# A change to a kernel

A Trainium2 kernel in raw Bass. Each change is traced through the code before it is run; then its result is given, and at the end why.

## The inputs

From the reference program:

~~~python
D_MODEL = 1024
BATCH = 1
SEQ = 256
DEPTH = 2
DEC_BATCH = 8
DEC_SEQ = 8
PAST_LEN = 1024
PAGE_SIZE = 128
HEAD_DIM = 64
N_MIX_HEADS = D_MODEL // HEAD_DIM
A_HEADS = 6
B_HEADS = 5
C_HEADS = N_MIX_HEADS - A_HEADS - B_HEADS
C_DK = 64
C_DV = HEAD_DIM
D_MIX = (A_HEADS + B_HEADS) * HEAD_DIM + C_HEADS * C_DV
D_FF = 2816
MOBA_BLOCK = 256
MOBA_TOPK = 3
MOBA_Q_BLOCK = 16
FOX_Q_BLOCK = 128
HGRN_CHUNK = 64
ROPE_THETA = 10000.0
FOX_BIAS_INIT = 2.0
EPS = 1e-6
NEG_BIG = -1e30
IN_SPLIT_SIZES = (A_HEADS * HEAD_DIM,) * 3 + (B_HEADS * HEAD_DIM,) * 3 + (B_HEADS,) + (C_HEADS * C_DK, C_HEADS * C_DK, C_HEADS * C_DV, C_HEADS * C_DV)
D_IN = sum(IN_SPLIT_SIZES)
kernel_name = 'hymba_moba_fox_hgrn2_macaron_step'
~~~

The reference program's inputs, by name, type and shape:

~~~text
x_prompt: float32 [1, 256, 1024]
x_sample: float32 [8, 8, 1024]
cache_moba_k: float32 [2, 80, 128, 6, 64]
cache_moba_v: float32 [2, 80, 128, 6, 64]
cache_fox_k: float32 [2, 80, 128, 5, 64]
cache_fox_v: float32 [2, 80, 128, 5, 64]
cache_fox_logf: float32 [2, 80, 128, 5]
state_hgrn: float32 [2, 8, 5, 64, 64]
page_table: int32 [8, 8]
norm_ffn1_g: float32 [2, 1024]
ffn1_w_gate: float32 [2, 1024, 2816]
ffn1_w_up: float32 [2, 1024, 2816]
ffn1_w_down: float32 [2, 2816, 1024]
norm_mix_g: float32 [2, 1024]
w_in: float32 [2, 1024, 3397]
fox_f_bias: float32 [2, 5]
hgrn_lb_logits: float32 [2, 320]
hgrn_norm_g: float32 [2, 64]
w_out: float32 [2, 1024, 1024]
norm_ffn2_g: float32 [2, 1024]
ffn2_w_gate: float32 [2, 1024, 2816]
ffn2_w_up: float32 [2, 1024, 2816]
ffn2_w_down: float32 [2, 2816, 1024]
norm_final_g: float32 [1024]
~~~

## The kernel

This version passes the check below. Parts that the changes do not touch are left out, as marked.

~~~python
import itertools
from contextlib import ExitStack
import numpy as np
import concourse.bass as bass
from concourse import mybir
F32 = mybir.dt.float32
F32R = mybir.dt.float32r
I32 = mybir.dt.int32
U32 = mybir.dt.uint32
ALU = mybir.AluOpType
ACT = mybir.ActivationFunctionType
AX = mybir.AxisListType
ds = bass.ds
D, SEQ, DEPTH, DB, DS = 1024, 256, 2, 8, 8
PAST, PAGE = 1024, 128
HD, AH, BH, CH = 64, 6, 5, 5
FF = 2816
NS = DB * DS
NT = SEQ + NS
KT_D = D // 128
FT = FF // 128
NPG = PAST // PAGE
NPOOL = DB * NPG * 5 // 4
BLK = 256
NBLK = PAST // BLK
EPS, NEG = 1e-6, -1e30
SCALE = HD ** -0.5
AW, BW = AH * HD, BH * HD
NH = AH + BH
ROWS = 112
# ... lines 31 to 54 left out
KEY_OUTS, VALUE_OUTS = (0, 2), (1, 3)
# ... lines 56 to 61 left out
GU, DOWN, WIN, WOUT = FT // 2, 6, WIN_CHUNKS // 2, 4
OFF = {"ffn1": 0, "down1": GU, "win": GU + DOWN, "wout": GU + DOWN + WIN,
       "ffn2": GU + DOWN + WIN + WOUT, "down2": 2 * GU + DOWN + WIN + WOUT}
USES = 2 * GU + 2 * DOWN + WIN + WOUT
# ... lines 66 to 89 left out
    half = HD // 2
# ... lines 91 to 127 left out
BLOCKS = DB * NBLK
def ring_units():
    order = []
    for L in range(DEPTH):
# ... lines 132 to 152 left out
END0 = LEVEL0 + 9
RING = 3
# ... lines 155 to 159 left out
    reads, previous, done, last = {}, {}, {}, {}
    for name in ring_units():
        bank, act = ring_bank(*name), read_by_act(name)
# ... lines 163 to 165 left out
        last[bank] = name
# ... lines 167 to 170 left out
        self.eng, self.sem, self.base, self.n = eng, sem, 0, 0
# ... lines 172 to 176 left out
    def link(self, ins):
        self.mark(ins)
        self.catch_up()
# ... lines 180 to 185 left out
def trunk(nc, a, outs):
    ctx = ExitStack()
    with ctx:
        def sb(name, shape, dt=F32, into=ctx):
            return into.enter_context(nc.sbuf_tensor(name, shape, dt))
        def sem(name):
            return ctx.enter_context(nc.semaphore(name))
        X = sb("X", [128, KT_D * NT + 64])
        xt = lambda k: X[:, k * NT:(k + 1) * NT]
        K = sb("K", [128, NC_COLS])
        cst = lambda name: K[:, C[name][0]:C[name][0] + C[name][1]]
# ... lines 197 to 200 left out
        pages = sb("pages", [1, DB * NPG], I32)
# ... lines 202 to 206 left out
        sqsum = sb("sqsum", [128, NT])
        rstd = sb("rstd", [128, NT])
        tmp = [sb(f"tmp{j}", [128, NT]) for j in range(4)]
        with ExitStack() as r8:
            key_pages = sb("key_pages", [128, 4, 768], F32, r8)
            weight_rows = sb("weight_rows", [ROWS, PAST], F32, r8)
        raw = [sb(f"raw{s}", [128, 8, 256]) for s in range(2)]
        with ExitStack() as r9:
            keys_t = [sb(f"keys_t{n}", [128, 12, 128], F32, r9) for n in range(2)]
            weight_cols = sb("weight_cols", [128, 9, ROWS], F32, r9)
        whi, wlo = [sb("whi0", [128, 8, 256], F32R)], [sb("wlo0", [128, 8, 256], F32R)]
        with ExitStack() as r0:
            whi.append(sb("whi1", [128, 8, 256], F32R, r0))
            wlo.append(sb("wlo1", [128, 8, 256], F32R, r0))
        idle = sb("idle", [128, 2 * 8 * 256])
        with ExitStack() as r1:
# ... lines 223 to 234 stand in the diff
        toks = sb("toks", [128, 5 * 384])
        tok = lambda tt: tokp[:, tt, :] if tt < 2 else toks[:, :]
        tokf = sb("tokf", [128, 3, BH])
        with ExitStack() as r6:
            oh = sb("oh", [128, 8, NT], F32R, r6)
            ol = sb("ol", [128, 8, NT], F32R, r6)
# ... lines 241 to 246 stand in the diff
        minus_max = sb("minus_max", [ROWS, DB, NBLK + 1])
        masked_max = sb("masked_max", [ROWS, NBLK + 1])
# ... lines 249 to 252 left out
        page_column = b[0][0:DB * NPG, 0:1 + DEPTH].bitcast(I32)
# ... lines 254 to 268 left out
        past_of = past[:, :].rearrange("p (l h b g) -> p l b g h", l=DEPTH, h=BH, b=DB)
# ... lines 270 to 273 left out
        PS = ctx.enter_context(nc.psum_tensor("PS", [128, 8, 512], F32))
# ... lines 275 to 278 left out
        wout_in = sem("wout_in")
# ... lines 280 to 300 left out
        rows_turned, rows_copied_dve, rows_copied_act = sem("rows_turned"), sem("rows_copied_dve"), sem("rows_copied_act")
        prompt_scores_ready, prompt_probs_ready, prompt_probs_turned, prompt_probs_copied, prompt_out_ready, prompt_out_copied, prompt_max_ready, prompt_exp_ready, prompt_scores_read = (
            sem(n) for n in ("prompt_scores_ready", "prompt_probs_ready", "prompt_probs_turned", "prompt_probs_copied", "prompt_out_ready", "prompt_out_copied",
                             "prompt_max_ready", "prompt_exp_ready", "prompt_scores_read"))
# ... lines 305 to 311 left out
        k_in = [sem(f"k_in{j}") for j in range(4)]
        v_in = [sem(f"v_in{j}") for j in range(NPG)]
        read_act = [sem(f"read_act{j}") for j in range(RING)]
# ... lines 315 to 319 left out
        keys_turned, block_scores_done, block_max_ready, row_max_ready, weights_ready = (
            sem(n) for n in ("keys_turned", "block_scores_done", "block_max_ready", "row_max_ready", "weights_ready"))
        products_cleared, forget_copied = sem("products_cleared"), sem("forget_copied")
        past_in, new_max_ready, new_weights_ready, factors_ready, weights_scaled = (
            sem(n) for n in ("past_in", "new_max_ready", "new_weights_ready", "factors_ready", "weights_scaled"))
# ... lines 325 to 327 left out
            sem(n) for n in ("x_turned", "gains_turned", "gains_ready", "past_logf_turned", "past_sums_ready", "later_pages_ready"))
        past_sums_copied = sem("past_sums_copied")
# ... lines 330 to 336 stand in the diff
        wu = [a["ffn1_w_up"], a["ffn2_w_up"]]
        wd = [a["ffn1_w_down"], a["ffn2_w_down"]]
        gu_v = lambda w: w.rearrange("l (k p) n -> p (l k) n", p=128)
        def tile_done(eng, j, first_ready, n, s, use):
            if j == 0:
                eng.wait_ge(first_ready, n + 1)
            else:
                eng.wait_ge(w_free[s], use + 2)
# ... lines 345 to 347 left out
        def _(sp):
            def fill(s, use, parts):
                sp.wait_ge(split_done[s], use + 1)
                for n, (dst, src) in enumerate(parts):
                    ins = sp.dma_start(dst, src)
                    ins.then_inc(raw_in[s], 16 if len(parts) == 2 else 32)
# ... lines 354 to 357 left out
            def down_chunks(f, L):
                wdv = wd[f].rearrange("l (k p) n -> p (l k) n", p=128)
                with sp.Fori(0, 2) as m:
                    for n in range(6):
                        dp, kk = divmod(n, 3)
                        nk = 8 if kk < 2 else FT - 16
                        fill(n % 2, L * USES + OFF[f"down{f + 1}"] + m * 3 + n // 2,
                             [(raw[n % 2][:, 0:nk, :], wdv[:, ds(L * FT + kk * 8, nk), ds(m * 512 + dp * 256, 256)])])
# ... lines 366 to 376 stand in the diff
                sp.dma_start(x_rows[n], xp[n]).then_inc(x_in[n], 16)
            sp.dma_start(x_rows[2][0:NS, :], a["x_sample"].rearrange("b t d -> (b t) d")).then_inc(x_in[2], 16)
            gu_chunk(0, 0, 0)
            sp.dma_start(pages[:, :], a["page_table"].rearrange("(o b) n -> o (b n)", o=1)).then_inc(page_table_in, 16)
            sp.dma_start(K[:, 128:], a["consts"][:, 128:]).then_inc(tables_in, 16)
            sp.wait_ge(page_table_in, 16)
            for L in range(DEPTH):
# ... lines 384 to 387 left out
                for c in range(WIN_CHUNKS):
                    s = c % 2
                    parts, second = [], None
                    for j in range(min(2, WIN_TILES - 2 * c)):
                        cols, _ = TILES[2 * c + j]
                        w = 128 // len(cols)
                        parts.append((raw[s][:, :, 128 * j:128 * j + w], winv[:, ds(L * 8, 8), cols[0]:cols[0] + w]))
                        if len(cols) == 2:
                            second = raw[s][:, :, 128 * j + 64:128 * j + 128], winv[:, ds(L * 8, 8), cols[1]:cols[1] + 64]
                    fill(s, L * USES + OFF["win"] + c // 2, parts)
                    if second is not None:
# ... lines 399 to 447 stand in the diff
                    nh = 2 - p0 // 64
                    sp.dma_start(outs["hgrn_state_prompt"][ds(L, 1), 0, hs:hs + nh, :, :].rearrange("l h d e -> (l h d) e"),
                                 prompt_state[p0:128, j, :]).then_inc(out_st, 16)
                    sp.dma_start(outs["hgrn_state_sample"][ds(L, 1), :, hs:hs + nh, :, :].rearrange("l b h d e -> (l h d) b e"),
                                 states[p0:128, j, :, :]).then_inc(out_st, 16)
                sp.wait_ge(keys_turned, (L + 1) * BLOCKS * 3)
# ... lines 454 to 459 left out
                for s, w in ((0, wg[0]), (1, wu[0])):
                    fill(s, L * USES + USES, [(raw[s][:, :, :], gu_v(w)[:, ds(nl * 8, 8), 0:256])])
            for n in range(3):
                sp.wait_ge(y_copied_act, n + 1)
                sp.wait_ge(y_copied_dve, n + 1)
                rows = 128 if n < 2 else NS
                r0 = 0 if n < 2 else 128 - NS
                dst = outs["y_prompt"].rearrange("b (n p) d -> (b n) p d", p=128)[n] if n < 2 else \
# ... lines 468 to 474 stand in the diff
        @block.gpsimd
        def _(pool):
# ... lines 477 to 484 left out
            vmv = a["cache_moba_v"].rearrange("l n p h d -> p (l n) (h d)")
            vfv = a["cache_fox_v"].rearrange("l n p h d -> p (l n) (h d)")
            pool.wait_ge(past_sums_copied, 1)
# ... lines 488 to 519 stand in the diff
            def hi(s, use, nk=8, w=256, halves=0):
                act.wait_ge(raw_in[s], (use + 1) * 32)
                if halves:
                    act.wait_ge(second_half_in[s], halves * 16)
                act.wait_ge(w_free[s], use + 1)
                act.activation(whi[s][:, 0:nk, 0:w], raw[s][:, 0:nk, 0:w], ACT.Copy).then_inc(hi_done[s], 1)
            def norm(w):
# ... lines 527 to 530 left out
                act.activation(rstd[:, :], PS[:, 7, 0:NT], ACT.Sqrt, bias=cst("eps"), scale=1.0 / D).then_inc(rms_ready, 1)
# ... lines 532 to 590 left out
            for L in range(DEPTH):
# ... lines 592 to 601 left out
                for c in range(2, WIN_CHUNKS):
# ... lines 603 to 628 left out
                    if c == 13:
                        copy_rows(7)
                        act.wait_ge(lower_bounds_ready, 1)
                        for j in range(3):
                            act.activation(b[0][:, j * NT:(j + 1) * NT], b[3][:, j * NT:(j + 1) * NT], ACT.Ln,
                                           bias=lbt[:, L, j:j + 1], scale=lbt[:, L, 3 + j:4 + j]).then_inc(rec_logf_ready, 1)
# ... lines 635 to 643 left out
                def block_exp(i):
                    q, n = divmod(i, NBLK)
                    Q = L * DB + q
                    act.wait_ge(block_max_ready, Q * NBLK + n + 1)
                    if Q:
                        act.wait_ge(weights_scaled, 5 * (Q - 1) + n + 1)
                        settle(act)
                    act.activation(weight_rows[:, 256 * n:256 * n + 256], PS[0:ROWS, 3 + n % 2, 256 * (n // 2):256 * (n // 2) + 256], ACT.Exp,
                                   bias=minus_max[:, q, n:n + 1], accum_out=exp_sums[:, q, n:n + 1]).then_inc(weights_ready, 1)
                def new_exp(q):
                    if q == 0:
                        act.wait_ge(new_max_ready, L + 1)
                    act.activation(new_row_all[:, q, :], new_row_all[:, q, :], ACT.Exp, bias=minus_max[:, q, NBLK:NBLK + 1],
                                   accum_out=exp_sums[:, q, NBLK:NBLK + 1]).then_inc(new_weights_ready, 1)
                def block_factors(q):
                    Q = L * DB + q
                    act.wait_ge(row_max_ready, Q + 1)
                    if Q:
# ... lines 662 to 668 stand in the diff
                    act.wait_ge(new_weights_ready, Q + 1)
                    act.wait_ge(factors_ready, Q + 1)
                    settle(act)
                    for n in range(NBLK):
                        act.activation(scaled[n], weight_rows[:, 256 * n:256 * n + 256], ACT.Copy, scale=factors[:, n:n + 1]).then_inc(weights_scaled, 1)
                    act.activation(new_scaled, new_row_all[:, q, :], ACT.Copy, scale=factors[:, NBLK:NBLK + 1]).then_inc(weights_scaled, 1)
                def copy_weights(q):
                    Q = L * DB + q
                    bank = ring_bank(L, "weights", q, 0)
                    act.wait_ge(weights_turned, 3 * Q + 1)
                    if Q:
                        act.wait_ge(value_sums_ready, Q)
                    act.activation(weight_cols[:, 0:4, :], PS[:, bank, 0:4 * ROWS].rearrange("p (g c) -> p g c", g=4), ACT.Copy).then_inc(read_act[bank], 1)
                def prompt_exp(h):
                    for t in range(2):
                        act.wait_ge(prompt_max_ready, L * 2 * NH + 2 * h + t + 1)
                        c0, c1 = ((0, 128), (128, 384))[t]
                        act.activation(probs[h % 4][:, c0:c1], probs[h % 4][:, c0:c1], ACT.Exp,
                                       bias=prob_stats[:, 4 * (h % 4) + t:4 * (h % 4) + t + 1],
# ... lines 688 to 693 left out
                def level_exp(l):
# ... lines 695 to 698 left out
                    act.activation(v[..., 0:h], v[..., 0:h], ACT.Exp, scale=-1.0).then_inc(decays_ready, 1)
                def end_exp():
# ... lines 701 to 704 left out
                    act.activation(b[3][:, :], b[3][:, :], ACT.Exp, scale=-1.0).then_inc(decays_ready, 1)
                def copy_cross():
                    act.wait_ge(level_products_ready, L * 9 + 9)
                    act.activation(a_cross[:, 0:2, :], PS[:, 5, 0:256].rearrange("p (h t) -> p h t", h=2), ACT.Copy).then_inc(cross_products_copied, 1)
                    act.activation(a_cross[:, 2:5, :], PS[:, 6, 0:384].rearrange("p (h t) -> p h t", h=3), ACT.Copy).then_inc(cross_products_copied, 1)
# ... lines 710 to 722 stand in the diff
                    act.wait_ge(prompt_out_copied, L * 6 + 6)
                    act.activation(oh[:, :, 0:SEQ], mixed[:, :, 0:SEQ], ACT.Copy).then_inc(out_hi_ready, 1)
                copy_keys(0, 0)
                copy_keys(0, 2)
# ... lines 727 to 733 stand in the diff
                    if i >= 1:
# ... lines 735 to 739 left out
                    if 1 <= i <= NH:
# ... lines 741 to 743 left out
                    if i == END0 - 2:
                        end_exp()
                    if i == END0:
                        copy_cross()
                    if i == END0 + 3:
                        rec_squares()
                    if i == END0 + 7:
# ... lines 751 to 772 stand in the diff
            act.activation(rstd[:, 0:3], PS[:, 6, 0:3], ACT.Sqrt, bias=cst("eps"), scale=1.0 / D).then_inc(rms_ready, 1)
            act.wait_ge(rstd_ready, DEPTH * 3 + 1)
            for tt in range(3):
                r = Y_ROWS[tt]
                act.wait_ge(y_turned, tt + 1)
                act.activation(P[r, tt * 1024:tt * 1024 + 512], PS[r, tt, :], ACT.Copy, scale=rstd[r, tt:tt + 1]).then_inc(y_copied_act, 1)
        @block.vector
        def _(dve):
# ... lines 781 to 785 left out
            def lo(s, use, nk=8, w=256):
                dve.wait_ge(hi_done[s], use + 1)
                dve.tensor_tensor(wlo[s][:, 0:nk, 0:w], raw[s][:, 0:nk, 0:w], whi[s][:, 0:nk, 0:w].bitcast(F32), ALU.subtract).then_inc(split_done[s], 1)
# ... lines 789 to 791 left out
            def low(w, k, hs, ls):
                dve.wait_ge(xh_ready, w * KT_D + k + 1)
                dve.scalar_tensor_tensor(ls[:, k, :], xt(k), gains[:, w * 8 + k:w * 8 + k + 1], hs[:, k, :].bitcast(F32),
                                         ALU.mult, ALU.subtract).then_inc(xl_ready, 1)
# ... lines 796 to 808 stand in the diff
                    if w == DEPTH * 3:
                        if j == 1:
                            square(k)
# ... lines 812 to 818 stand in the diff
                u0 = L * USES + OFF[f"ffn{f + 1}"]
                def gate(i, j):
                    tile_done(dve, j, gate_ready, L * 2 * GU + f * GU + i, 0, u0 + i)
                    dve.tensor_tensor(tmp[j][:, :], PS[:, j, 0:NT], rstd[:, :], ALU.mult).then_inc(gate_scaled, 1)
                def up(i, j):
# ... lines 824 to 826 left out
                    dve.tensor_tensor(tmp[2 + j][:, :], tmp[j][:, :], PS[:, 2 + j, 0:NT], ALU.mult).then_inc(up_used, 1)
# ... lines 828 to 830 left out
                    link(dve.tensor_tensor(tmp[2 + j][:, :], tmp[2 + j][:, :], rstd[:, :], ALU.mult))
                    link(dve.tensor_scalar(hs, t, 1.0, None, ALU.mult))
                    dve.tensor_tensor(ls, t, hs.bitcast(F32), ALU.subtract).then_inc(h_done, 1)
                def gate_up(i):
                    gate(i, 0)
                    gate(i, 1)
                    lo(0, u0 + i + 1)
# ... lines 838 to 844 stand in the diff
                norm(w0)
# ... lines 846 to 919 left out
            for L in range(DEPTH):
# ... lines 921 to 1015 left out
                for t in range(WIN_TILES):
# ... lines 1017 to 1059 left out
                        rec_keys(0)
                    if t % 2 == 1 and t // 2 + 2 < WIN_CHUNKS:
# ... lines 1062 to 1067 stand in the diff
                rec_keys(1)
                def copy_keys(i, u):
                    bank = ring_bank(L, "keys", i, u)
                    dve.wait_ge(keys_turned, (L * BLOCKS + i) * 3 + u + 1)
                    if L * BLOCKS + i >= 2:
                        dve.wait_ge(block_scores_done, L * BLOCKS + i - 1)
# ... lines 1074 to 1103 left out
                def copy_weights(q):
                    Q = L * DB + q
# ... lines 1106 to 1113 left out
                def scale_outputs(q):
                    Q = L * DB + q
# ... lines 1116 to 1120 left out
                def copy_outputs(q):
                    bank = ring_bank(L, "out", q)
                    dve.wait_ge(outputs_turned, L * DB + q + 1)
                    cols = slice(SEQ + DS * q, SEQ + DS * q + DS)
                    half = slice(0, 64), slice(64, 128)
                    every = lambda r, c, n, w: PS[r, bank, c:c + n * w].rearrange("p (j c) -> p j c", c=w)[:, :, 0:DS]
                    ch.mark(dve.tensor_copy(mixed[half[0], 1:5, cols], every(half[0], 0, 4, 32)))
                    ch.mark(dve.tensor_copy(mixed[half[1], 1:5, cols], every(half[1], 8, 4, 32)))
                    ch.mark(dve.tensor_copy(mixed[half[0], 0:6:5, cols], every(half[0], ROWS + 16, 2, 64)))
                    dve.tensor_copy(mixed[half[1], 0, cols], PS[half[1], bank, ROWS + 48:ROWS + 56]).then_inc(read_dve[bank], 1)
                    dve.wait_ge(*was_read(L, "out", q))
                    ch.catch_up()
                    give(outputs_copied)
# ... lines 1134 to 1273 left out
                def prompt_out_lo():
                    dve.wait_ge(out_hi_ready, L * 2 + 1)
                    dve.tensor_tensor(ol[:, :, 0:SEQ], mixed[:, :, 0:SEQ], oh[:, :, 0:SEQ].bitcast(F32), ALU.subtract).then_inc(out_lo_ready, 1)
                for i in range(BLOCKS):
# ... lines 1278 to 1286 left out
                        take_diagonal()
                    if LEVEL0 + 2 <= i <= LEVEL0 + 8:
# ... lines 1289 to 1296 stand in the diff
                        copy_prompt_state()
                    if i == END0 + 4:
                        sample_states()
                    if i + 1 < BLOCKS:
# ... lines 1301 to 1315 left out
                    if i == END0 - 1:
                        end_keys()
                    if i == END0 + 1:
                        spread()
                    if i == END0 + 6:
# ... lines 1321 to 1345 stand in the diff
            dve.reciprocal(rstd[:, 0:3], rstd[:, 0:3]).then_inc(rstd_ready, 1)
            dve.wait_ge(rstd_ready, DEPTH * 3 + 1)
            for tt in range(3):
                r = Y_ROWS[tt]
                dve.wait_ge(y_turned, 3 + tt + 1)
                dve.tensor_scalar(P[r, tt * 1024 + 512:tt * 1024 + 1024], PS[r, 3 + tt, :], rstd[r, tt:tt + 1], None, ALU.mult).then_inc(y_copied_dve, 1)
        @block.tensor
        def _(te):
            ident = cst("ident")
# ... lines 1355 to 1364 left out
            ALLR = slice(0, 128)
# ... lines 1366 to 1370 left out
            def ffn(f, L):
# ... lines 1372 to 1375 left out
                kts = [(k, k, ALLR) for k in range(KT_D)]
# ... lines 1377 to 1395 left out
                def down(m, y_tiles=None):
                    for n in range(6):
# ... lines 1398 to 1401 left out
                        kts = [(k, kk * 8 + k, ALLR) for k in range(8 if kk < 2 else FT - 16)]
# ... lines 1403 to 1450 left out
            for L in range(DEPTH):
# ... lines 1452 to 1535 left out
                def turn_keys(i, u):
                    q, n = divmod(i, NBLK)
                    bank = ring(L, "keys", i, u)
# ... lines 1539 to 1549 stand in the diff
                for u in range(3):
                    turn_keys(0, u)
                turn_rows(14)
                def block_scores(i):
                    q, n = divmod(i, NBLK)
                    Q = L * DB + q
                    for u in range(3):
                        te.wait_ge(*was_read(L, "keys", i, u))
                    if L * BLOCKS + i >= 2:
                        te.wait_ge(weights_ready, L * BLOCKS + i - 1)
# ... lines 1560 to 1566 left out
                def turn_weights(q):
                    Q = L * DB + q
                    for u in range(2):
                        te.wait_ge(weights_scaled, 5 * Q + 2 * u + 2)
# ... lines 1571 to 1575 left out
                    te.wait_ge(weights_scaled, 5 * Q + 5)
                    bank = ring(L, "weights", q, 2)
                    te.transpose(PS[0:NS, bank, 0:ROWS], new_scaled, ident[0:ROWS, 0:ROWS]).then_inc(weights_turned, 1)
                def values(q):
                    Q = L * DB + q
                    for u in range(3):
                        te.wait_ge(*was_read(L, "weights", q, u))
# ... lines 1583 to 1593 stand in the diff
                        te.matmul(PS[groups[g], bank, 0:128], weight_cols[0:NS, NPG, groups[g]], new_value(c)[:, 0:128], start=False, stop=True, skip_group_check=True)
                    for g, (c, to) in enumerate(GROUP_REST):
                        last = te.matmul(PS[groups[g], bank, to:to + 64], weight_cols[0:NS, NPG, groups[g]], new_value(c)[:, 0:64], start=False, stop=True, skip_group_check=True)
# ... lines 1597 to 1627 left out
                def prompt_out(n):
                    pr, hf = divmod(n, 2)
# ... lines 1630 to 1637 left out
                    te.matmul(out[:, 128:256], tok(1)[:, g * 384 + c0:g * 384 + c0 + 64], probs_t[n % 2][:, 256:384], start=False, stop=True,
                              skip_group_check=True).then_inc(prompt_out_ready, 1)
# ... lines 1640 to 1778 left out
                with te.Fori(0, 2) as m:
                    for dp in range(2):
# ... lines 1781 to 1789 stand in the diff
                                last = dense(PS[:, 4 + 2 * dp + j, 0:NT], s, slice(128 * j, 128 * j + 128), (oh, ol), kts, s == 0, s == 1)
                                if j == 1:
                                    last.then_inc(w_free[s], 1)
                                elif s == 1:
# ... lines 1794 to 1823 left out
~~~

## The check

Each version is built for the chip and then run in the instruction-level simulator with its race detector on. The run must end, and the outputs must be finite and agree with the reference within bounds. A version can fail by a data race, a semaphore race, a deadlock, NaN or inf, wrong values, a read of memory that it has not written, or a refusal by the build. The simulator fills memory that was never written with NaN and refuses most reads of bytes that still belong to an earlier tile.

## Change 1, to the kernel above

~~~diff
--- before.py
+++ after.py
@@ -223,12 +223,14 @@
             xh = sb("xh", [128, 9, NT], F32R, r1)
             xl = sb("xl", [128, 9, NT], F32R, r1)
         value_pages = sb("value_pages", [128, NPG, AW + BW])
+        LATE = 5
         sb("value_rest", [128, 18 * NT - NPG * (AW + BW)])
         with ExitStack() as r2:
             hh = sb("hh", [128, FT, NT], F32R, r2)
             hl = sb("hl", [128, FT, NT], F32R, r2)
         P = sb("P", [128, 32 * NT + 64])
         pt = lambda n: P[:, n * NT:(n + 1) * NT]
+        late_pages = P[:, 0:LATE * (AW + BW)].rearrange("p (n c) -> p n c", n=LATE)
         ROW_AT = [384 * n for n in (0, 2, 1, 3, 4)]
         p3 = lambda n: P[:, n * NT:(n + 3) * NT].rearrange("p (j t) -> p j t", j=3)
         tokp = sb("tokp", [128, 2, 5 * 384])
@@ -241,6 +243,8 @@
         b = [sb(f"b{i}", [128, 3 * NT]) for i in range(5)]
         end_keys_t = sb("end_keys_t", [128, 3, 384])
         states = sb("states", [128, 3, DB, 64])
+        early_pages = states[:, :, :, :].rearrange("p j b e -> p (j b e)").rearrange("p (n c) -> p n c", n=2)
+        EARLY = (4, 5)
         new_row_all = sb("new_row_all", [ROWS, DB, NS])
         gate_bias = sb("gate_bias", [ROWS, NBLK + 1])
         gate_sums = sb("gate_sums", [64, 4, NBLK])
@@ -330,7 +334,9 @@
         out_hi_ready, out_lo_ready = sem("out_hi_ready"), sem("out_lo_ready")
         y_turned, y_copied_act, y_copied_dve, f_out = sem("y_turned"), sem("y_copied_act"), sem("y_copied_dve"), sem("y_out")
         first_squares_ready, first_squares_added = sem("first_squares_ready"), sem("first_squares_added")
-        out_tok, out_st = sem("out_tok"), sem("out_state")
+        out_tok, out_keys, out_st = sem("out_tok"), sem("out_keys"), sem("out_state")
+        early_k_in = sem("early_k_in")
+        squares_ready, squares_added = sem("squares_ready"), sem("squares_added")
         block = ctx.enter_context(nc.Block())
         SMALL = DEPTH * 6
         wg = [a["ffn1_w_gate"], a["ffn2_w_gate"]]
@@ -366,11 +372,12 @@
             def wout_chunks(L, m):
                 u = L * USES + OFF["wout"] + m
                 rows = lambda r0, n: a["w_out"][ds(L, 1), r0:r0 + n, ds(m * 256, 256)]
-                fill(0, u, [(raw[0][:, 0:5, :], rows(0, 640).rearrange("l (k p) n -> p (l k) n", p=128))])
+                tiles = lambda r0, n: rows(r0, n).rearrange("l (k p) n -> p (l k) n", p=128)
+                fill(0, u, [(raw[0][:, 0:4, :], tiles(0, 512))])
                 sp.wait_ge(split_done[1], u + 1)
-                sp.dma_start(raw[1][0:64, 0, :], rows(640, 64).rearrange("l p n -> (l p) n")).then_inc(wout_in, 16)
-                fill(1, u, [(raw[1][64:128, 0, :], rows(960, 64).rearrange("l p n -> (l p) n")),
-                            (raw[1][:, 1:3, :], rows(704, 256).rearrange("l (k p) n -> p (l k) n", p=128))])
+                sp.dma_start(raw[1][:, 0:1, :], tiles(512, 128)).then_inc(wout_in, 16)
+                sp.dma_start(raw[1][0:64, 1, :], rows(640, 64).rearrange("l p n -> (l p) n")).then_inc(wout_in, 16)
+                fill(1, u, [(raw[1][64:128, 1, :], rows(960, 64).rearrange("l p n -> (l p) n")), (raw[1][:, 2:4, :], tiles(704, 256))])
             sp.dma_start(K[:, 0:128], a["consts"][:, 0:128]).then_inc(ident_in, 16)
             xp = a["x_prompt"].rearrange("b (n p) d -> (b n) p d", p=128)
             for n in range(2):
@@ -399,49 +406,58 @@
                         sp.dma_start(*second).then_inc(second_half_in[s], 16)
                 kmv = a["cache_moba_k"].rearrange("l n p h d -> p (l n) (h d)")
                 kfv = a["cache_fox_k"].rearrange("l n p h d -> p (l n) (h d)")
+                def load_page(q, pg, to, landed):
+                    page = sp.value_load(pages[0:1, q * NPG + pg:q * NPG + pg + 1], min_val=0, max_val=NPOOL - 1)
+                    sp.dma_start(to[:, 0:AW], kmv[:, ds(page + L * NPOOL, 1), :].rearrange("p a c -> p (a c)")).then_inc(landed, 16)
+                    sp.dma_start(to[:, AW:AW + BW], kfv[:, ds(page + L * NPOOL, 1), :].rearrange("p a c -> p (a c)")).then_inc(landed, 16)
                 def key_page(q, pg):
                     Q, s = L * DB + q, pg % 4
                     if q == 0 and pg < 4:
                         for w in range(2):
                             sp.wait_ge(split_done[w], L * USES + OFF["wout"] + 1)
+                    elif q == 1 and pg < 2:
+                        sp.wait_ge(keys_turned, 3 * (L * BLOCKS) + 2 + pg)
                     else:
                         block, a_ = divmod(Q * NPG + pg - 4, 2)
                         sp.wait_ge(keys_turned, 3 * block + 2 + a_)
-                    page = sp.value_load(pages[0:1, q * NPG + pg:q * NPG + pg + 1], min_val=0, max_val=NPOOL - 1)
-                    sp.dma_start(key_pages[:, s, 0:AW], kmv[:, ds(page + L * NPOOL, 1), :].rearrange("p a c -> p (a c)")).then_inc(k_in[s], 16)
-                    sp.dma_start(key_pages[:, s, AW:AW + BW], kfv[:, ds(page + L * NPOOL, 1), :].rearrange("p a c -> p (a c)")).then_inc(k_in[s], 16)
-                def store_tokens(groups):
+                    load_page(q, pg, key_pages[:, s, :], k_in[s])
+                def store_tokens(groups, stored):
                     for g in groups:
                         op, os, w = TOKEN_OUTS[g]
                         pv = outs[op].rearrange("l b (n p) h d -> p (l b n) (h d)", p=128)
                         sv = outs[os].rearrange("l b t h d -> l (b t) (h d)")
-                        sp.dma_start(pv[:, ds(L * 2, 2), :], tokp[:, 0:2, g * 384:g * 384 + w]).then_inc(out_tok, 16)
-                        sp.dma_start(sv[ds(L, 1), :, :].rearrange("l t c -> (l t) c"), toks[0:NS, g * 384:g * 384 + w]).then_inc(out_tok, 16)
+                        sp.dma_start(pv[:, ds(L * 2, 2), :], tokp[:, 0:2, g * 384:g * 384 + w]).then_inc(stored, 16)
+                        sp.dma_start(sv[ds(L, 1), :, :].rearrange("l t c -> (l t) c"), toks[0:NS, g * 384:g * 384 + w]).then_inc(stored, 16)
                 def load_states():
                     sp.wait_ge(win_used, L * (WIN_TILES + 1) + WIN_TILES + 5)
                     for j, hs in enumerate((0, 2, 3)):
                         sp.dma_start(states[:, j, :, :],
                                      a["state_hgrn"][ds(L, 1), :, hs:hs + 2, :, :].rearrange("l b h d e -> (l h d) b e")
                                      ).then_inc(states_in, 16)
+                if L:
+                    sp.wait_ge(out_st, L * 96)
+                for n, pg in enumerate(EARLY):
+                    load_page(0, pg, early_pages[:, n, :], early_k_in)
                 sp.wait_ge(forget_copied, L + 1)
                 sp.wait_ge(rows_copied_dve, L * 8 + 3)
                 sp.wait_ge(rows_copied_act, L * 7 + 3)
-                store_tokens(KEY_OUTS)
+                store_tokens(KEY_OUTS, out_keys)
                 sp.dma_start(outs["fox_logf_prompt"].rearrange("l b (n p) h -> p (l b n) h", p=128)[:, ds(L * 2, 2), :],
-                             tokf[:, 0:2, :]).then_inc(out_tok, 16)
+                             tokf[:, 0:2, :]).then_inc(out_keys, 16)
                 sp.dma_start(outs["fox_logf_sample"].rearrange("l b t h -> l (b t) h")[ds(L, 1), :, :].rearrange("l t h -> (l t) h"),
-                             tokf[0:NS, 2, :]).then_inc(out_tok, 16)
-                for pg in range(6):
-                    key_page(0, pg)
-                load_states()
-                sp.wait_ge(rows_copied_dve, L * 8 + 6)
-                sp.wait_ge(rows_copied_act, L * 7 + 6)
-                for pg, g in zip((6, 7), VALUE_OUTS):
-                    key_page(0, pg)
-                    store_tokens((g,))
+                             tokf[0:NS, 2, :]).then_inc(out_keys, 16)
+                for pg in range(NPG):
+                    if pg not in EARLY:
+                        key_page(0, pg)
                 for q in range(1, DB):
                     for pg in range(NPG):
                         key_page(q, pg)
+                        if q == 1 and pg % 4 == 3:
+                            sp.wait_ge(rows_copied_dve, L * 8 + 6)
+                            sp.wait_ge(rows_copied_act, L * 7 + 6)
+                            store_tokens((VALUE_OUTS[pg // 4],), out_tok)
+                        if (q, pg) == (3, 3):
+                            load_states()
                 sp.wait_ge(prompt_state_copied, L + 1)
                 sp.wait_ge(sample_states_done, L + 1)
                 for j, (hs, p0) in enumerate(((0, 0), (2, 0), (4, 64))):
@@ -468,7 +484,8 @@
                     outs["y_sample"].rearrange("b t d -> (b t) d")
                 sp.dma_start(dst, P[r0:r0 + rows, n * 1024:(n + 1) * 1024]).then_inc(f_out, 16)
             sp.wait_ge(f_out, 48)
-            sp.wait_ge(out_tok, 10 * 16 * DEPTH)
+            sp.wait_ge(out_tok, 4 * 16 * DEPTH)
+            sp.wait_ge(out_keys, 6 * 16 * DEPTH)
             sp.wait_ge(out_st, 6 * 16 * DEPTH)
             for s in range(2):
                 sp.wait_ge(raw_in[s], 32 * (DEPTH * USES + 1))
@@ -488,32 +505,44 @@
             for L in range(DEPTH):
                 def add_past(i):
                     q, n = divmod(i, NBLK)
-                    if i < 2:
+                    if i < 3:
                         pool.wait_ge(pads_cleared, L + 1)
                     else:
                         pool.wait_ge(keys_turned, 3 * (L * BLOCKS + i - 1))
                     pg = 2 * (n % 2)
-                    pool.tensor_copy(key_pages[:, pg:pg + 2, AW + BW:AW + BW + BH], past_of[:, L, q, 2 * n:2 * n + 2, :]).then_inc(past_in, 1)
-                def load_values(q, half):
-                    for pg in range(4 * half, 4 * half + 4):
+                    to = early_pages if i == 2 else key_pages[:, pg:pg + 2, :]
+                    pool.tensor_copy(to[:, :, AW + BW:AW + BW + BH], past_of[:, L, q, 2 * n:2 * n + 2, :]).then_inc(past_in, 1)
+                def load_page(q, pg, to, landed):
+                    page = pool.value_load(pages[0:1, q * NPG + pg:q * NPG + pg + 1], min_val=0, max_val=NPOOL - 1)
+                    pool.dma_start(to[:, 0:AW], vmv[:, ds(page + L * NPOOL, 1), :].rearrange("p a c -> p (a c)")).then_inc(landed, 16)
+                    pool.dma_start(to[:, AW:AW + BW], vfv[:, ds(page + L * NPOOL, 1), :].rearrange("p a c -> p (a c)")).then_inc(landed, 16)
+                def load_values(q, first, count):
+                    for pg in range(first, first + count):
                         pool.wait_ge(values_used, (L * DB + q) * NPG + pg + 1)
-                        page = pool.value_load(pages[0:1, q * NPG + pg:q * NPG + pg + 1], min_val=0, max_val=NPOOL - 1)
-                        pool.dma_start(value_pages[:, pg, 0:AW], vmv[:, ds(page + L * NPOOL, 1), :].rearrange("p a c -> p (a c)")).then_inc(v_in[pg], 16)
-                        pool.dma_start(value_pages[:, pg, AW:AW + BW], vfv[:, ds(page + L * NPOOL, 1), :].rearrange("p a c -> p (a c)")).then_inc(v_in[pg], 16)
-                add_past(0)
-                add_past(1)
+                        load_page(q, pg, value_pages[:, pg, :], v_in[pg])
+                def load_late_values(first, count):
+                    pool.wait_ge(prompt_scores_ready, (L + 1) * NH)
+                    for pg in range(first, first + count):
+                        load_page(DB - 1, pg, late_pages[:, pg, :], v_in[pg])
+                for i in range(3):
+                    add_past(i)
                 pool.wait_ge(win_used, L * (WIN_TILES + 1) + WIN_TILES + 5)
                 settle(pool)
-                load_values(0, 0)
-                load_values(0, 1)
+                for i, first, count in ((3, 0, 2), (4, 2, 2), (5, 4, 2)):
+                    load_values(0, first, count)
+                    add_past(i)
+                load_values(0, 6, 2)
                 pool.memset(a_blocks[:, :, :], 0.0).then_inc(products_cleared, 1)
-                add_past(2)
                 for i in range(BLOCKS):
                     q, n = divmod(i, NBLK)
-                    if i + 3 < BLOCKS:
+                    if 6 <= i + 3 < BLOCKS:
                         add_past(i + 3)
-                    if n >= 2 and q >= 1:
-                        load_values(q, n - 2)
+                    if n >= 2 and 1 <= q < DB - 1:
+                        load_values(q, 4 * (n - 2), 4)
+                    if n < 2 and q == DB - 2:
+                        load_late_values(3 * n, 3 - n)
+                    if n == 2 and q == DB - 1:
+                        load_values(q, LATE, NPG - LATE)
         @block.scalar
         def _(act):
             ch = Chain(act, scalar_step)
@@ -662,7 +691,7 @@
                         act.wait_ge(weights_scaled, 5 * Q)
                     act.activation(factors[:, :], masked_max[:, :], ACT.Exp, bias=row_stats[:, 0:1]).then_inc(factors_ready, 1)
                     if q == 0:
-                        act.wait_ge(out_tok, (L + 1) * 160)
+                        act.wait_ge(out_keys, (L + 1) * 96)
                     if Q:
                         act.wait_ge(weights_turned, 3 * Q)
                     act.wait_ge(weights_ready, (Q + 1) * NBLK)
@@ -710,13 +739,15 @@
                 def rec_squares():
                     act.wait_ge(rec_out_ready, L + 1)
                     act.activation(b[4][:, :].rearrange("p (j t) -> p j t", j=3), PS[:, 5:8, 0:NT], ACT.Square).then_inc(rec_squares_ready, 1)
-                def rec_rstd():
+                def copy_mean_squares():
                     for j in range(3):
                         bank = ring_bank(L, "squares", j)
                         act.wait_ge(rec_mean_squares_ready, L * 3 + j + 1)
-                        act.activation(b[3][:, j * NT:(j + 1) * NT], PS[:, bank, 0:NT], ACT.Ln, bias=cst("eps"), scale=1.0 / HD).then_inc(read_act[bank], 1)
+                        act.activation(b[3][:, j * NT:(j + 1) * NT], PS[:, bank, 0:NT], ACT.Copy).then_inc(read_act[bank], 1)
+                def rec_rstd():
                     for j in range(3):
                         act.wait_ge(*was_read(L, "squares", j))
+                    ch.link(act.activation(b[3][:, :], b[3][:, :], ACT.Ln, bias=cst("eps"), scale=1.0 / HD))
                     act.activation(b[3][:, :], b[3][:, :], ACT.Exp, scale=-0.5).then_inc(rec_rstd_ready, 1)
                 def prompt_out_hi():
                     act.wait_ge(mixed_ready, L + 1)
@@ -727,7 +758,7 @@
                 for i in range(BLOCKS):
                     q, n = divmod(i, NBLK)
                     if i == END0 + 5:
-                        rec_rstd()
+                        copy_mean_squares()
                     if i + 1 < BLOCKS:
                         copy_keys(i + 1, 0)
                         copy_keys(i + 1, 2)
@@ -751,22 +782,31 @@
                         prompt_out_hi()
                     if n == 1 and q >= 1:
                         copy_weights(q - 1)
+                    if i == END0 + 5:
+                        rec_rstd()
                     if 3 <= i <= NH + 2:
                         copy_probs(i - 3)
                 block_exp(BLOCKS - 1)
                 block_factors(DB - 1)
                 copy_weights(DB - 1)
                 act.wait_ge(block_scores_done, (L + 1) * BLOCKS)
-                hi(0, L * USES + OFF["wout"], 5)
+                hi(0, L * USES + OFF["wout"], 4)
+                act.wait_ge(wout_in, 32 * (L * 4 + 1))
+                hi(1, L * USES + OFF["wout"], 4)
                 act.wait_ge(outputs_copied, (L + 1) * DB)
                 act.activation(oh[:, :, SEQ:NT], mixed[:, :, SEQ:NT], ACT.Copy).then_inc(out_hi_ready, 1)
                 for p in range(4):
                     u = L * USES + OFF["wout"] + p
-                    act.wait_ge(wout_in, 16 * (L * 4 + p + 1))
-                    hi(1, u, 3)
-                    hi(0, u + 1, 5 if p < 3 else 8)
+                    hi(0, u + 1, 4 if p < 3 else 8)
                     for k in (2 * p, 2 * p + 1):
+                        if k % 2 and p < 3:
+                            act.wait_ge(wout_in, 32 * (L * 4 + p + 2))
+                            hi(1, u + 1, 4)
                         split_x(L * 3 + 2, xh, k)
+                        n = L * KT_D + k
+                        if n >= 2:
+                            act.wait_ge(squares_added, n - 1)
+                        act.activation(tmp[k % 2][:, :], xt(k), ACT.Square).then_inc(squares_ready, 1)
                 ffn(1, L, xh if L + 1 < DEPTH else None)
             ch.link(act.activation(junk[:, :], cst("eps"), ACT.Sqrt))
             act.wait_ge(ms_ready, DEPTH * 3 + 1)
@@ -796,13 +836,19 @@
             def square(k):
                 link(dve.tensor_tensor(tmp[2][:, :], xt(k), xt(k), ALU.mult))
                 link(dve.tensor_tensor(sqsum[:, 0:NT], sqsum[:, 0:NT], tmp[2][:, :], ALU.add))
-            def accumulate(w, p, scale, s, use, after):
+            def add_square(n):
+                dve.wait_ge(squares_ready, n + 1)
+                dve.tensor_tensor(sqsum[:, 0:NT], sqsum[:, 0:NT], tmp[n % 2][:, :], ALU.add).then_inc(squares_added, 1)
+                dve.wait_ge(squares_added, n + 1)
+            def accumulate(w, p, scale, s, use, after, squared=None, between=None):
                 for j in range(2):
                     k = 2 * p + j
                     tile_done(dve, j, acc_ready, (w - 1) * 4 + p, s, use)
                     dve.scalar_tensor_tensor(xt(k), PS[:, 4 + k % 4, 0:NT], scale, xt(k), ALU.mult, ALU.add).then_inc(acc_used, 1)
                     dve.wait_ge(acc_used, 4 + (w - 1) * KT_D + k + 1)
-                    if j == 0:
+                    if j == 1 and between is not None:
+                        between()
+                    if j == 0 and squared is None:
                         square(k)
                     if after is not None:
                         low(w, k, *after)
@@ -812,7 +858,9 @@
                             if p == 3:
                                 give(sqsum_ready)
                         dve.tensor_scalar(xt(k), xt(k), gains[:, w * 8 + k:w * 8 + k + 1], None, ALU.mult).then_inc(y_scaled, 1)
-                    if j == 1 and w < DEPTH * 3:
+                    if squared is not None:
+                        add_square(squared + k)
+                    elif j == 1 and w < DEPTH * 3:
                         square(k)
             def ffn(f, L, after):
                 w0 = L * 3 + 2 * f
@@ -838,7 +886,8 @@
                     up(i, 0)
                     up(i, 1)
                 if f == 1:
-                    dve.wait_ge(out_tok, L * 10 * 16 + 10 * 16)
+                    dve.wait_ge(out_tok, L * 64 + 64)
+                    dve.wait_ge(out_keys, L * 96 + 96)
                     dve.wait_ge(out_st, L * 96 + 96)
                 if w0:
                     lo(1, u0)
@@ -1062,6 +1111,9 @@
                         c = t // 2 + 2
                         lo(c % 2, L * USES + OFF["win"] + c // 2, 8, 256 if c < WIN_CHUNKS - 1 else 128)
                     if t == 23:
+                        if L:
+                            dve.wait_ge(out_st, L * 96)
+                        link(dve.memset(early_pages[:, :, AW + BW:], 0.0))
                         link(dve.memset(key_pages[:, :, AW + BW:], 0.0))
                         give(pads_cleared)
                 give(win_used)
@@ -1289,8 +1341,6 @@
                         take(i - LEVEL0 - 1)
                     if n == 3 and q >= 1:
                         scale_outputs(q - 1)
-                    if n == 0 and q >= 2:
-                        copy_outputs(q - 2)
                     if i == END0 + 1:
                         copy_end_keys()
                     if i == END0 + 3:
@@ -1321,25 +1371,27 @@
                         rec_outputs()
                     if n == 1 and q >= 1:
                         copy_weights(q - 1)
+                    if n == 3 and 1 <= q < DB - 1:
+                        copy_outputs(q - 1)
                 q = DB - 1
                 block_stats(BLOCKS - 1)
                 gates(q)
-                prompt_out_lo()
                 copy_outputs(q - 1)
                 norms(q)
                 copy_weights(q)
+                prompt_out_lo()
+                lo(0, L * USES + OFF["wout"], 4)
+                lo(1, L * USES + OFF["wout"], 4)
                 scale_outputs(q)
                 copy_outputs(q)
-                lo(0, L * USES + OFF["wout"], 5)
                 dve.wait_ge(out_hi_ready, L * 2 + 2)
                 dve.tensor_tensor(ol[:, :, SEQ:NT], mixed[:, :, SEQ:NT], oh[:, :, SEQ:NT].bitcast(F32), ALU.subtract).then_inc(out_lo_ready, 1)
                 link(dve.memset(sqsum[:, :], 0.0))
                 settle(dve)
                 for p in range(4):
                     u = L * USES + OFF["wout"] + p
-                    lo(1, u, 3)
-                    lo(0, u + 1, 5 if p < 3 else 8)
-                    accumulate(L * 3 + 2, p, 1.0, 1, u, (xh, xl))
+                    lo(0, u + 1, 4 if p < 3 else 8)
+                    accumulate(L * 3 + 2, p, 1.0, 1, u, (xh, xl), L * KT_D, (lambda: lo(1, u + 1, 4)) if p < 3 else None)
                 give(sqsum_ready)
                 ffn(1, L, (xh, xl) if L + 1 < DEPTH else None)
             dve.wait_ge(rms_ready, DEPTH * 3 + 1)
@@ -1539,11 +1591,15 @@
                     for j in range(4):
                         a_, pr = divmod(4 * u + j, 6)
                         pg = 2 * n + a_
-                        if j == 0 or pr == 0:
-                            te.wait_ge(k_in[pg % 4], ((L * DB + q) * 2 + pg // 4) * 32 + 32)
+                        early = q == 0 and pg in EARLY
+                        if (j == 0 or pr == 0) and early:
+                            te.wait_ge(early_k_in, (L + 1) * 64)
+                        elif j == 0 or pr == 0:
+                            skipped = L + 1 if q or pg > EARLY[-1] else L
+                            te.wait_ge(k_in[pg % 4], ((L * DB + q) * 2 + pg // 4 + 1 - (skipped if pg % 4 < 2 else 0)) * 32)
                         if u == 0 and j == 0:
                             te.wait_ge(past_in, L * BLOCKS + i + 1)
-                        last = te.transpose(PS[:, bank, 128 * j:128 * j + 128], key_pages[:, pg % 4, 128 * pr:128 * pr + 128], ident)
+                        last = te.transpose(PS[:, bank, 128 * j:128 * j + 128], (early_pages[:, pg - EARLY[0], :] if early else key_pages[:, pg % 4, :])[:, 128 * pr:128 * pr + 128], ident)
                     last.then_inc(keys_turned, 1)
                 turn_rows(12)
                 turn_rows(13)
@@ -1583,11 +1639,14 @@
                     bank = ring(L, "values", q)
                     groups = [slice(32 * g, 32 * g + w) for g, w in enumerate(GROUP_ROWS)]
                     for pg in range(NPG):
-                        te.wait_ge(v_in[pg], Q * 32 + 32)
+                        late = q == DB - 1 and pg < LATE
+                        page = (late_pages if late else value_pages)[:, pg, :]
+                        loads = DB if pg < LATE and q >= DB - 2 else q + 1
+                        te.wait_ge(v_in[pg], (L * DB + loads) * 32)
                         for g, c in enumerate(GROUP_PAIR):
-                            te.matmul(PS[groups[g], bank, 0:128], weight_cols[:, pg, groups[g]], value_pages[:, pg, c:c + 128], start=pg == 0, stop=False, skip_group_check=True)
+                            te.matmul(PS[groups[g], bank, 0:128], weight_cols[:, pg, groups[g]], page[:, c:c + 128], start=pg == 0, stop=False, skip_group_check=True)
                         for g, (c, to) in enumerate(GROUP_REST):
-                            last = te.matmul(PS[groups[g], bank, to:to + 64], weight_cols[:, pg, groups[g]], value_pages[:, pg, c:c + 64], start=False, stop=False, skip_group_check=True)
+                            last = te.matmul(PS[groups[g], bank, to:to + 64], weight_cols[:, pg, groups[g]], page[:, c:c + 64], start=False, stop=False, skip_group_check=True)
                         last.then_inc(values_used, 1)
                     new_value = lambda c: toks[0:NS, c + (384 if c < AW else 3 * 384 - AW):]
                     for g, c in enumerate(GROUP_PAIR):
@@ -1781,9 +1840,9 @@
                         for s in range(2):
                             chunk(s, L * USES + OFF["wout"] + m * 2 + dp)
                             if s == 0:
-                                kts = [(k, k, ALLR) for k in range(5)]
+                                kts = [(k, k, ALLR) for k in range(4)]
                             else:
-                                kts = [(0, 5, ALLR), (1, 6, ALLR), (2, 7, ALLR)]
+                                kts = [(k, 4 + k, ALLR) for k in range(4)]
                             for j in range(2):
                                 if s == 0:
                                     te.wait_ge(acc_used, L * 24 + 8 + m * 4 + 2 * dp + j + 1)
~~~

### Trace

1. The diff, in order.
 - Names: `late_pages` (P columns 0 to 3520), `early_pages` (`states`, viewed as 2 x 768), and the semaphores `out_keys`, `early_k_in`, `squares_ready`, `squares_added`.
 - SP: the `wout` chunks become 4+4 k-tiles, with two `wout_in` DMAs per chunk.
 - SP keys: pages 4 and 5 of q=0 go to `early_pages`; token stores are split over `out_keys` and `out_tok`; value stores move to q=1, `load_states` to (3,3).
 - Pool: `add_past(2)` writes `early_pages`; `load_late_values` fetches pages 0..4 of q=7 into P during q=6.
 - ACT: the `block_factors` wait is now on `out_keys`; mean squares are copied, then Ln; `hi(1)` runs earlier; `Square` goes to `tmp[k%2]`.
 - DVE: `add_square`, `between`, new end waits, pads of `early_pages`, reordered `copy_outputs`, `prompt_out_lo` and `lo`.
 - TE: `k_in`, `early_k_in` and `v_in` counts, page selection, 4+4 k-tiles.

2. `early_pages` bytes. `states` is 3*8*64 = 1536 columns, exactly 2*768. `oh` and `ol` take 2*8*320 = 5120 columns; once r6 closes, `b` (4800) and `end_keys_t` (1152) reach 5952, so `states` lies past `ol`. The DMAs write columns 0..703 of each page, the DVE memset 704..767, and Pool five of those after `pads_cleared`. All parts are written before `turn_keys(2)`, which waits `early_k_in` 64 (four DMAs of 16) and `past_in`.

3. Could `load_states` overwrite unread early pages? It follows `key_page(3,3)`, with block = (27-4)//2 = 11 and a_ = 1, so SP has waited `keys_turned` 36 past the layer's base. Block 2 is finished at 9. In layer 1, SP and DVE wait `out_st` 96, which is six DMAs of layer 0. Closed.

4. `k_in` counts. Layer 0, q=0, pg 0: 0+0+1-0 = 1, so 32. q=1, pg 0: 2+0+1-1 = 2, so 64; slot 0 has then received q0 pg0 and q1 pg0. Layer 1, q=0, pg 0: 16+0+1-1 = 16, so 512; layer 0 gave 15 loads. Slot 2 skips nothing. `key_page(1, pg<2)` waits for block 0, the slot's last reader; each refill follows a turn that waited for the previous load. These counts agree.

5. Token stores. Keys and logf make 4+2 = 6 DMAs, 96 per layer; values 4, 64 per layer. The waits use 96 and 64, and SP ends on the same. What `scaled` covers is defined in omitted lines; TE reads value columns in `values` until the end, so the changed guard cannot be faulted on the printed lines.

6. `wout` chunks. `raw` lies over `key_pages` (3072) and `weight_rows` (1024). `raw[1][:, 0:4, :]` is columns 2048..3071, inside `key_pages`, which is free after `keys_turned`. `wlo[0][:, 0:4]` is columns 2048..3071 of its region; `weight_cols` starts at 3072 (two `keys_t` of 1536). So `lo(0)` before the last `values` no longer touches `weight_cols`. The `keys_t` readers are finished, since ACT waits `block_scores_done`. `raw_in[1]` receives 16+16 and `wout_in` 32 per chunk, each matched. Views placed in `idle` under `whi[1]` and `wlo[1]` are in omitted lines.

7. Do `between` and the ACT loop form a cycle? For p=0, DVE's j=0 needs `split_x(k=0)` and the square of k=0; ACT supplies both before its odd k. DVE's j=1 raises `acc_used` and then `lo(1, u+1)` waits for `hi(1, u+1)`. ACT runs that before `split_x(k=1)`, needing `w_free[1]` at u+2, which TE gives at the end of chunk u. Then DVE's `low` gets xh. Nothing waits backwards. For the squares, n=2 waits `squares_added` 1, which is the reader of `tmp[0]`; for L=1, n=8 waits 7.

8. Late loads into P. `load_late_values` waits `prompt_scores_ready` (L+1)*11. Other residents of P columns 0..3519 are in omitted lines. The buffer is read by `values(7)` only.

9. `v_in` counts for pages 0..4, layer 0. Pool issues q=0..5 in order: load 6 of page 0 is q=5's, at i=22 (n=2). At i=24 (q=6, n=0) comes `load_late_values(0, 3)`: load 7 of `v_in[0..2]`. At i=25 come pages 3 and 4. q=6's own load is the eighth, at i=26 or 27. TE uses `loads = DB if pg < LATE and q >= DB - 2 else q + 1`, so q=6 and q=7 wait 8*32 = 256, meaning both loads have landed; the swapped order is covered. For q=5 the wait is 6*32 = 192.

10. Can load 7 count toward q=5's 192? Earlier, a page's next load stood behind `pool.wait_ge(values_used, ...)`, hence behind TE's wait for the previous load. The late load has no such wait. What precedes it on Pool: at i=24, `add_past(27)` waits `keys_turned` 3*26 = 78, so blocks 0..25 are turned; at i=25 `add_past(28)` waits 81, through block 26. `prompt_scores_ready` says nothing of q=5's landing.

11. Has `values(5)` passed its wait by then? It needs weight columns, and ACT's `copy_weights(5)` runs at i=25 (n=1, q=6), after `copy_keys(26, 0)` in that same trip, which needs block 26's keys. So `values(5)` follows the turn of block 26's first unit, whereas the first late load needs only block 25. Nothing therefore puts the late issue after TE's `v_in[pg] >= 192`; Pool can have loads 6 and 7 of one page in flight on one semaphore.

12. Does the Pool queue order their completion? The Trainium skill's DMA page says two DMAs through one engine are not ordered in completion. It also warns that two DMAs in flight sharing one semaphore let a later one's early increments fill the count. After five loads the count is 160. 32 more can come from one DMA of q=5 and one late DMA, or from both late DMAs alone. TE would then multiply with `value_pages` of q=5 not fully landed. The different destination buffer does not help, because the count is shared.

13. Pages 5..7 keep the `values_used` guard: q=6 waits 7*32, and q=7's load through `load_values(q, LATE, 3)` waits for `values(6)`. Only pages 0..4 are exposed, in both layers.

14. Weighing. Keys, stores, `wout` chunks and squares close on their printed waits; some aliases stay unseen. The standing fault is the wait of 192 (and its layer 1 counterpart), which increments of the late load can meet. The missing order holds on every schedule, and the race detector should report it as a semaphore race. The remaining chance of a pass rests on the simulator treating DMAs of one queue as completing in order.

Verdict before the run: it fails with a semaphore race (chance of passing: 27 in 100).

### Result

The version failed with a semaphore race.

~~~text
SemaphoreRace: PE (I-14371) waits for semaphore $193 v_in0 >= 192, which can be met by Pool (I-4154) (incremented it to 176), Pool (I-4159) (incremented it to 192) and also by Pool (I-4318) (incremented it to 208), Pool (I-4323) (incremented it to 224): on hardware the wait may pass after either.
~~~

## Trying a fix

Step 10 found it, confirmed by steps 11 and 12: PE's `v_in0 >= 192` in `values(5)` counts Pool's I-4154 and I-4159, while late I-4318 and I-4323 lack a `values_used` guard. Issuing them behind `load_values(6, ...)` supplies that order for pages 0 to 4.

~~~diff
--- before.py
+++ after.py
@@ -540,6 +540,6 @@
                     if n >= 2 and 1 <= q < DB - 1:
                         load_values(q, 4 * (n - 2), 4)
-                    if n < 2 and q == DB - 2:
-                        load_late_values(3 * n, 3 - n)
+                    if n >= 2 and q == DB - 2:
+                        load_late_values(3 * (n - 2), 5 - n)
                     if n == 2 and q == DB - 1:
                         load_values(q, LATE, NPG - LATE)
~~~

At i=26 late pages 0 to 2 follow the guards of q=6's pages 0 to 3; at i=27 pages 3 and 4 follow those of 4 to 7. Each guard lies behind `values(5)`'s wait, and `values(6)` still counts both loads. No wait, count or semaphore is added, so a new deadlock is unlikely. The remaining risk is a hidden fault, in P's other residents, `scaled`, or the reordered `wout` work. Chance of passing: 77 in 100.

The patched version passed the check.

The race report is gone with late pages 0 to 2 behind the i=26 guards and pages 3 and 4 behind those of i=27; the patched version was not run on a chip. The patch cures the fault but adds more order than needed: it gives up issuing at i=24 and i=25. A separate semaphore for the late loads would be another place to mend. That the guards mean `values(5)` rests on the starting count of `values_used`, likely set in left-out lines.

## Why change 1 failed

The deciding rule is on the Trainium skill's DMA page: two DMAs in flight that share a semaphore can let a wait pass before the earlier one has landed. A later DMA's increment that the wait does not count is safe only when it is ordered after the wait, or after the increments that the wait counted. Before the change, each load into `value_pages` stood behind `pool.wait_ge(values_used, ...)`, hence behind TE's previous wait. A chip could multiply q=5's weights with stale `value_pages` (not run).

The trace in hindsight. The forecast before the run was right. Steps 9 to 12 decided it, and they hold: the swapped order of loads, the absent `values_used` guard, and a count that either pair can fill. Steps 5, 6 and 8 left aliases and stored columns to omitted lines, and step 11 leaned on ACT's printed order and on `copy_keys`, whose body is omitted. The result settles step 14's remaining doubt: the checker does not take DMAs from one queue as completing in order. The patched version keeps the same aliases and stores, so the doubts of steps 5, 6 and 8 do not fail this check.

To carry over. When a prefetch into a second buffer keeps the old load's semaphore but drops the wait that held it back, check every earlier wait on that semaphore: the new DMA must be ordered after that wait or after the increments that the wait counts, or the wait's count must include the new DMA.
